# Gated stick-breaking attention block with pooling branch for prompt and sample rows

A Trainium2 kernel in Tile, and a series of changes to it. Each change is traced through the code, then its result is given.

The kernel normalises and transposes the input rows in two halves, stores them as a rounded high part and a low part (`hhi`, `hlo`), and projects them with three matmuls per contraction step in `proj`. For each head, `Stream` and `sample_stream` turn scores into stick-breaking weights with two sigmoids, a reversed product scan and a carry from block to block, then transpose the weights and multiply them with the values. Python generators interleave one head's attention with the next head's projection: `run` advances the generator with the smallest share done, and `settle` traces deferred closures when the virtual `clock` passes their time. Keys and values of the first half are spilled to DRAM and reloaded in the second half. Tile derives the waits between engines from the tile accesses, and each tag's `bufs` bounds how many of its tiles are live.

## The inputs

The reference program's inputs, by name, type and shape:

~~~text
x_prompt: float32 [1, 2048, 1024]
x_sample: float32 [1, 64, 1024]
cache_k: float32 [1, 1, 4096, 8, 128]
cache_v: float32 [1, 1, 4096, 8, 128]
state_pool: float32 [1, 1, 15, 1024]
norm_g: float32 [1, 1024]
w_in: float32 [1, 1024, 8192]
w_pool: float32 [1, 4, 256, 256]
pool_scale: float32 [1, 1024]
w_br_a: float32 [1, 1024, 1024]
w_br_b: float32 [1, 1024, 1024]
w_out: float32 [1, 1024, 1024]
final_g: float32 [1024]
~~~

## The kernel

This version passes the check below. Parts that the changes do not touch are left out, as marked.

~~~python
from contextlib import ExitStack
import concourse.bass as bass
import concourse.tile as tile
from concourse import bass_utils, mybir
from concourse.masks import make_identity
from concourse._compat import with_exitstack
F32 = mybir.dt.float32
F32R = mybir.dt.float32r
AF = mybir.ActivationFunctionType
ALU = mybir.AluOpType
PSUM = bass.MemoryType.PSUM
DRAM = bass.MemoryType.DRAM
P = 128
D = 1024
KT = D // P
H = 8
DH = 128
SEQ = 2048
DEC = 64
PAST = 4096
RA = SEQ // 2 + DEC
RB = SEQ // 2
R = SEQ + DEC
WINDOWS = (2, 4, 8, 16)
BUF = 15
EPS = 1e-6
SCALE = DH ** -0.5
NEG = -1e30
OFF_Q, OFF_K, OFF_V, OFF_GA, OFF_U, OFF_GB, OFF_M = (i * 1024 for i in range(7))
GROUPS_A = ((0, 512), (512, 256), (768, 320))
GROUPS_B = ((0, 512), (512, 512))
FINE_A = ((0, 256), (256, 256), (512, 256), (768, 320))
FINE_B = ((0, 256), (256, 256), (512, 256), (768, 256))
NR = 352
WFORMS = ("b11", "b21", "t2", "t1", "t3", "b22", "t4")
# ... lines 36 to 42 left out
):
    nc = tc.nc
    E = mybir.EngineType
# ... lines 46 to 51 left out
    dram = ctx.enter_context(tc.tile_pool(name="dram", bufs=1, space=DRAM))
    aT_d = dram.tile([D, R], F32, name="aT_d")
    bT_d = dram.tile([D, R], F32, name="bT_d")
    gb_d = dram.tile([D, R], F32, name="gb_d")
    sm_d = dram.tile([2 * D, R], F32, name="sm_d")
    mp_d = dram.tile([D, R], F32, name="mp_d")
    m_d = dram.tile([D, R], F32, name="m_d")
    tw_d = dram.tile([3, 4, D // 2, D // 2], F32, name="tw_d")
    const = ctx.enter_context(tc.tile_pool(name="const", bufs=1))
    ident = const.tile([P, P], F32, name="ident")
    make_identity(nc, ident)
    identr = const.tile([P, P], F32R, name="identr")
    rstd = const.tile([P, 17], F32, name="rstd")
    def split(hi, lo, src, eng=None):
        if eng == "v":
            nc.vector.tensor_copy(hi, src)
        else:
            nc.scalar.copy(hi, src)
        (nc.gpsimd if eng == "g" else nc.vector).tensor_tensor(lo, src, hi.bitcast(F32), op=ALU.subtract)
# ... lines 71 to 79 left out
    def row_tile(half, i):
        if half == 0 and i == 8:
            return xs, DEC
        r0 = half * 1024 + i * P
        return xp[r0:r0 + P], P
    clock = [0.0]
    waiting = []
    def mm_ns(n):
        return max(107.0, n * 0.4167)
    def defer(delay, fn):
        waiting.append((clock[0] + delay, fn))
    def settle(final=False):
        due = True
        while due:
            due = [w for w in waiting if final or w[0] <= clock[0]]
            for w in due:
                waiting.remove(w)
                clock[0] += w[1]() or 0.0
    def run(*gens):
        gens = [[g, t, 0.0] for g, t in gens if g is not None]
        while gens:
            g = min(gens, key=lambda x: x[2] / x[1])
            try:
                ns = next(g[0])
                g[2] += ns
                clock[0] += ns
            except StopIteration:
                gens.remove(g)
            settle()
    def chain(*gs):
        for g in gs:
            yield from g
    def take(gen, ns):
        t = 0.0
        while t < ns:
            try:
                d = next(gen)
            except StopIteration:
                return
            t += d
            yield d
    with ExitStack() as front:
        pool = front.enter_context(tc.tile_pool(name="front", bufs=1, side="left"))
        psum = front.enter_context(tc.tile_pool(name="fpsum", bufs=2, space=PSUM))
        sidex = ExitStack()
        side = sidex.enter_context(tc.tile_pool(name="side", bufs=1, side="right"))
        attx = ExitStack()
        attp = attx.enter_context(tc.tile_pool(name="attp", bufs=1, side="right"))
        def stage(name):
            return side.tile([P, 528], F32, name=name, tag="st", bufs=4)
        def outgoing(name):
            return pool.tile([P, 512], F32, name=name, tag="out", bufs=3)
        mask2 = side.tile([P, DEC], F32R, name="mask2")
        ident2 = side.tile([P, DEC], F32, name="ident2")
        pscale = side.tile([P, KT], F32, name="pscale")
        icnt = side.tile([P, 16], F32, name="icnt")
        hist = side.tile([P, KT, BUF], F32, name="hist")
        shist = side.tile([P, KT, BUF], F32, name="shist")
        ss = pool.tile([P, 17], F32, name="ss")
        sq = [pool.tile([P, 17], F32, name=f"sq{i}") for i in range(2)]
        nc.vector.memset(ss, 1.0)
        nc.scalar.activation(sq[0], ss, AF.Sqrt)
        hhi = pool.tile([P, KT, RA], F32R, name="hhi")
        hlo = pool.tile([P, KT, RA], F32R, name="hlo")
        def square_sum(c, b, m, xt):
            jk = attp.tile([P, 528], F32, name="jk", tag="be", bufs=8)
            acc = pool.tile([P, 1], F32, name="acc", tag="acc", bufs=4)
            nc.scalar.activation(jk[0:m, 0:512], xt[0:m, 0:512], AF.Square,
                                 accum_out=ss[0:m, c:c + 1] if b == 0 else acc[0:m])
            if b == 1:
                nc.vector.tensor_tensor(ss[0:m, c:c + 1], ss[0:m, c:c + 1], acc[0:m], op=ALU.add)
        def root(c0, n):
            rsqrt_of_mean(rstd[:, c0:c0 + n], ss[:, c0:c0 + n], [t[:, c0:c0 + n] for t in sq])
        def load_x(half, i, b, t):
            src, m = row_tile(half, i)
            nc.sync.dma_start(t[0:m, 0:512], src[:, b * 512:(b + 1) * 512])
            return m
        def gain_row():
            ones = side.tile([P, P], F32, name="ones", tag="sgs", bufs=2)
            nc.gpsimd.memset(ones[0:1], 1.0)
            row = attp.tile([P, 2, 512], F32, name="g_row", tag="v", bufs=4)
            nc.sync.dma_start(row[0:1], norm_g[0:1].rearrange("o (b c) -> o b c", b=2))
            return ones, row
        def spread_gain(ones, row):
            for b in range(2):
                gain0.append(psum.tile([P, 512], F32, name="att"))
                nc.tensor.matmul(gain0[b], ones[0:1], row[0:1, b], start=True, stop=True)
        def normalise(half, i, b, m, xt, gain):
            c = half * 9 + i
            x = xt[0:m, 0:512]
            nc.vector.scalar_tensor_tensor(x, x, rstd[0:m, c:c + 1], gain[b][0:m, 0:512],
                                           op0=ALU.mult, op1=ALU.mult)
        def turned_h(m, xt, name="tr"):
            tr = psum.tile([P, 512], F32, name=name)
            trv = tr.rearrange("p (j r) -> p j r", j=4)
            for j in range(4):
                nc.tensor.transpose(trv[:, j, 0:m], xt[0:m, j * P:(j + 1) * P], ident[0:m, 0:m])
            return trv[:, :, 0:m]
        def block_h(t, i, b, m):
            return t[:, b * 4:b * 4 + 4, i * P:i * P + m]
        def transposed_h(i, b, m, xt):
            split(block_h(hhi, i, b, m), block_h(hlo, i, b, m), turned_h(m, xt))
            return 436.0
        x0 = {}
        gain0 = []
        def rows0(i):
            return DEC if i == 8 else P
        def fetch_x0(i, bs=(0, 1)):
            for b in bs:
                if i < 4:
                    xt = attp.tile([P, 512], F32, name="xt", tag=("khi", "klo")[b], bufs=4)
                elif i < 6:
                    xt = attp.tile([P, 512], F32, name="xt", tag=("kraw", "vraw")[b], bufs=2)
                else:
                    if b == 0:
                        x0[i] = attp.tile([P, 2, 512], F32, name="xt2", tag="v", bufs=4)
                    xt = x0[i][:, b]
                load_x(0, i, b, xt)
                x0[i, b] = xt
        def squares_x0(i):
            for b in range(2):
                square_sum(i, b, rows0(i), x0[i, b])
        def normalise_x0(i):
            for b in range(2):
                normalise(0, i, b, rows0(i), x0[i, b], gain0)
        def stats1():
            for i in range(8):
                for b in range(2):
                    xt = stage("xs")
                    load_x(1, i, b, xt)
                    square_sum(9 + i, b, P, xt)
                yield 1.0
            root(9, 8)
        x1 = {}
        gain1 = []
        def fetch_x1(i):
            for b in range(2):
                x1[i, b] = attp.tile([P, 528], F32, name="xb", tag="be", bufs=8)
                load_x(1, i, b, x1[i, b])
        def ready_x1(i):
            for b in range(2):
                normalise(1, i, b, P, x1[i, b], gain1)
        def prepare_h1():
            for b in range(2):
                gain1.append(attp.tile([P, 513], F32, name="g_bc", tag="om", bufs=3))
                nc.sync.dma_start(gain1[b][:, 0:512], norm_g[0:1, b * 512:(b + 1) * 512].broadcast_to([P, 512]))
            for i in range(4):
                fetch_x1(i)
            ready_x1(0)
        def build_h1(i0, i1):
            for i in range(i0, i1):
                if i < 7:
                    ready_x1(i + 1)
                for b in range(2):
                    yield transposed_h(i, b, P, x1[i, b])
                if i < 4:
                    fetch_x1(i + 4)
        def raw_w(col, k, spare=False):
            if spare:
                raw = attp.tile([P, 513], F32, name="raws", tag="om", bufs=3)[:, 0:512].rearrange("p (k c) -> p k c", k=4)
            else:
                raw = pool.tile([P, 4, P], F32, name="raw", tag="raw", bufs=3)
            nc.sync.dma_start(raw, win[:, col:col + P].rearrange("(k p) c -> p k c", p=P)[:, k:k + 4, :])
            return raw
        def form_w(spare=False):
            if spare:
                return [attp.tile([P, KT, P], F32R, name=nm, tag="a", bufs=2) for nm in ("wqhi", "wqlo")]
            return [pool.tile([P, KT, P], F32R, name=nm, tag=nm, bufs=2) for nm in ("whi", "wlo")]
        def load_w(col, eng=None, spare=False):
            whi, wlo = form_w(spare)
            for k in range(0, KT, 4):
                split(whi[:, k:k + 4], wlo[:, k:k + 4], raw_w(col, k), eng)
            return whi, wlo
        def proj(groups, slabs, eng=None, ws=()):
            ws = list(ws) + [load_w(col, eng, n == 2) for n, (col, _) in enumerate(slabs) if n >= len(ws)]
            for g, (c0, n) in enumerate(groups):
                for (whi, wlo), (_, evac) in zip(ws, slabs):
                    ps = psum.tile([P, 512], F32, name="pj")
                    for k in range(KT):
                        nc.tensor.matmul(ps[:, 0:n], whi[:, k], hhi[:, k, c0:c0 + n], start=k == 0, stop=False)
                        nc.tensor.matmul(ps[:, 0:n], whi[:, k], hlo[:, k, c0:c0 + n], start=False, stop=False)
                        nc.tensor.matmul(ps[:, 0:n], wlo[:, k], hhi[:, k, c0:c0 + n], start=False, stop=k == KT - 1)
                        if k == KT - 1:
                            evac(g, c0, n, ps)
                        if k % 2:
                            yield 6 * mm_ns(n)
        def groups_of(half):
            return GROUPS_A if half == 0 else GROUPS_B
        def slab_ns(half):
            return 24 * sum(mm_ns(n) for _, n in groups_of(half))
        def gate_evac(half, dst, row, silu):
            def evac(g, c0, n, ps):
                s = outgoing("sgm")
# ... lines 273 to 278 left out
        def merge_gate(half, c):
            return (OFF_M + c * P, gate_evac(half, sm_d, c * P, False))
        def branch_gate(half, c):
            return (OFF_GB + c * P, gate_evac(half, gb_d, c * P, True))
        def pool_group(half, gi):
# ... lines 284 to 286 left out
            wraw = pool.tile([P, 2, 256], F32, name="wraw", tag="raw", bufs=3)
            nc.sync.dma_start(wraw, w_pool[0, gi].rearrange("(k p) c -> p k c", p=P))
            wphi = side.tile([P, 2, 256], F32R, name="wphi")
            wplo = side.tile([P, 2, 256], F32R, name="wplo")
            split(wphi, wplo, wraw)
            def pooled(hi, lo, t0, n, ext, start):
                cur, width = ext, 1
                while width < w:
                    nxt = side.tile([P, 528], F32, name=f"s{2 * width}")
# ... lines 296 to 308 left out
            def evac_u(s):
                c = gi * 2 + s
                def evac(g, c0, n, ps):
                    hi = side.tile([P, 512], F32R, name="phi", tag="qhi", bufs=3)
                    lo = side.tile([P, 512], F32R, name="plo", tag="qlo", bufs=3)
# ... lines 314 to 333 left out
                    if s == 1:
                        for t in range(2):
                            row, r0 = (gi * 2 + t) * P, half * RA + c0
                            gates[t, g] = attp.tile([P, 528], F32, name="gbl", tag="be", bufs=8)
# ... lines 338 to 341 left out
            def mapped(g, c0, n, s):
                r0 = half * RA + c0
                c = gi * 2 + s
                pb = psum.tile([P, 512], F32, name="z")
# ... lines 346 to 357 left out
        def tail_out(c, src, dst):
            tr = psum.tile([P, 512], F32, name="tr")
            nc.tensor.transpose(tr[0:BUF, 0:P], src, ident)
            t = side.tile([P, P], F32, name="tl", tag="sgs", bufs=2)
# ... lines 362 to 364 left out
        def constants():
            nc.vector.tensor_copy(identr, ident)
            mtmp = side.tile([P, P], F32, name="mtmp", tag="sgs", bufs=2)
            nc.gpsimd.memset(mtmp, 0.0)
            nc.gpsimd.affine_select(out=mtmp, in_=mtmp, compare_op=ALU.is_gt, fill=NEG, base=0,
                                    pattern=[[-1, P]], channel_multiplier=1)
            for src, dst in ((mtmp, mask2), (ident, ident2)):
                nc.vector.tensor_copy(dst[0:DEC], src[0:DEC, 0:DEC])
                nc.vector.tensor_copy(dst[DEC:P], src[DEC:P, DEC:P])
            for i in range(16):
                nc.gpsimd.memset(icnt[:, i:i + 1], 1.0 / (i + 1))
        def load_state():
# ... lines 377 to 381 left out
            def turned():
                tr = psum.tile([P, 512], F32, name="tr")
# ... lines 384 to 391 left out
        sq_d = [dram.tile([P, DEC], F32, name=f"sq_d{i}") for i in range(H)]
        sg_d = [dram.tile([P, DEC], F32, name=f"sg_d{i}") for i in range(H)]
        sk_d = [dram.tile([P, DEC], F32, name=f"sk_d{i}") for i in range(H)]
        sv_d = [dram.tile([DEC, P], F32, name=f"sv_d{i}") for i in range(H)]
        def kchunk():
            return (attp.tile([P, 512], F32R, name="khi", tag="khi", bufs=4),
                    attp.tile([P, 512], F32R, name="klo", tag="klo", bufs=4))
        def vchunk():
            t = attp.tile([P, 2, 512], F32R, name="v", tag="v", bufs=4)
            return t[:, 0], t[:, 1]
        def natural(src, rows, dst):
            tr = psum.tile([P, 512], F32, name="tr")
            nt = (rows + P - 1) // P
            m = min(rows, P)
            for j in range(nt):
                nc.tensor.transpose(tr[0:m, j * P:(j + 1) * P], src[:, j * m:(j + 1) * m], ident)
            nat = outgoing("nat")
            nc.scalar.copy(nat[0:m, 0:nt * P], tr[0:m, 0:nt * P])
            for t in dst:
                nc.sync.dma_start(t.rearrange("(j p) d -> p j d", p=m),
                                    nat[0:m, 0:nt * P].rearrange("p (j d) -> p j d", d=P))
            return nat
        def later_rows(src, dst):
            def rows():
                natural(src, DEC, dst)
                return 107.0
            defer(2500, rows)
        def head_proj(half, hd, fine=False, ws=()):
            groups = groups_of(half)
            col = hd * P
            out = {"k": {}, "v": {}, "q": {}, "g": {}}
            c0h = half * 2
            def staged(g, c0, n, ps):
                st = stage("kst")
                nc.scalar.copy(st[:, 0:n], ps[:, 0:n])
                return st, min(n, 1024 - c0), c0 // 512, c0 % 512
            def spill(kind, c, o, src):
                if half == 0:
                    if o == 0:
                        kvd[kind, hd, c] = dram.tile([P, 512], F32, name=f"{kind}d{hd}_{c}")
                    n = src.shape[-1]
                    nc.sync.dma_start(kvd[kind, hd, c][:, o:o + n], src)
            def evac_k(g, c0, n, ps):
# ... lines 435 to 437 left out
                khi, klo = out["k"][c0h + c]
                split(khi[:, o:o + npr], klo[:, o:o + npr], st[:, 0:npr], "v")
                spill("k", c, o, st[:, 0:npr])
                if npr < n:
                    nc.sync.dma_start(sk_d[hd], st[:, npr:n])
                def rows():
                    r0 = half * 1024 + c0
                    natural(st[:, 0:npr], npr, [kp[r0:r0 + npr, hd, :]])
                    if npr < n:
                        later_rows(st[:, npr:n], [ksm[:, hd, :]])
                    return npr * 0.85
                defer(6500 if fine else 2500, rows)
            def evac_v(g, c0, n, ps):
                st, npr, c, o = staged(g, c0, n, ps)
                if o == 0:
                    out["v"][c0h + c] = vchunk()
                vhi, vlo = out["v"][c0h + c]
                def rows():
                    r0 = half * 1024 + c0
                    nat = natural(st[:, 0:npr], npr, [vp[r0:r0 + npr, hd, :]])
                    split(vhi[:, o:o + npr], vlo[:, o:o + npr], nat[:, 0:npr], "v" if fine else None)
                    spill("v", c, o, nat[:, 0:npr])
                    if npr < n:
                        later_rows(st[:, npr:n], [vsm[:, hd, :], sv_d[hd]])
                    return npr * 0.85
                defer(6500 if fine else 2500, rows)
            def evac_q(g, c0, n, ps):
                npr = min(n, 1024 - c0)
                blk, b0 = c0h + c0 // 512, c0 % 512
                if b0 == 0:
                    out["q"][blk] = (side.tile([P, 512], F32R, name="qhi", tag="qhi", bufs=3),
                                     side.tile([P, 512], F32R, name="qlo", tag="qlo", bufs=3))
                qhi, qlo = out["q"][blk]
                split(qhi[:, b0:b0 + npr], qlo[:, b0:b0 + npr], ps[:, 0:npr])
                if npr < n:
                    t = side.tile([P, P], F32, name="qsm", tag="sgs", bufs=2)
                    nc.scalar.copy(t[:, 0:DEC], ps[:, npr:n])
                    nc.sync.dma_start(sq_d[hd], t[:, 0:DEC])
            def evac_g(g, c0, n, ps):
                npr = min(n, 1024 - c0)
                blk, b0 = c0h + c0 // 512, c0 % 512
                if b0 == 0:
                    turn[0] += 1
                    out["g"][blk] = side.tile([P, 528], F32, name="sga", tag=f"s{2 << turn[0] % 4}")
                t = out["g"][blk][:, b0:b0 + npr]
                nc.scalar.activation(t, ps[:, 0:npr], AF.Sigmoid)
                nc.vector.tensor_tensor(t, ps[:, 0:npr], t, op=ALU.mult)
                if npr < n:
                    t = side.tile([P, P], F32, name="gsm", tag="sgs", bufs=2)
                    nc.scalar.activation(t[:, 0:DEC], ps[:, npr:n], AF.Sigmoid)
                    nc.vector.tensor_tensor(t[:, 0:DEC], ps[:, npr:n], t[:, 0:DEC], op=ALU.mult)
                    nc.sync.dma_start(sg_d[hd], t[:, 0:DEC])
            if fine:
                yield from proj(FINE_B if half else FINE_A,
                                [(OFF_K + col, evac_k), (OFF_V + col, evac_v), (OFF_Q + col, evac_q)], None if half else "g", ws)
            else:
                yield from proj(groups, [(OFF_K + col, evac_k)])
                yield from proj(groups, [(OFF_V + col, evac_v)])
                yield from proj(groups, [(OFF_Q + col, evac_q)])
            yield from proj(groups, [(OFF_GA + col, evac_g)])
            heads[half, hd] = out
        def strictly_causal(t, fill):
            nc.gpsimd.affine_select(out=t, in_=t, compare_op=ALU.is_gt, fill=fill, base=0,
                                    pattern=[[-1, P]], channel_multiplier=1)
        def complements(carry):
            om = attp.tile([P, 513], F32, name="om", tag="om", bufs=3)
            if carry is None:
                nc.gpsimd.memset(om[:, 512:513], 1.0)
            else:
                nc.gpsimd.tensor_copy(om[:, 512:513], carry)
            return om
        def weights_of_block(z, off, om, diag=False, be=None, ahead=None):
            if be is None:
                be = attp.tile([P, 528], F32, name="be", tag="be", bufs=8)
            nc.scalar.activation(om[:, off:512], z[:, off:512], AF.Sigmoid, scale=-SCALE)
            nc.scalar.activation(be[:, off:512], z[:, off:512], AF.Sigmoid, scale=SCALE)
            if diag:
                strictly_causal(om[:, 384:512], 1.0)
                strictly_causal(be[:, 384:512], 0.0)
            if ahead is not None:
                ahead()
            rev = om[:, off:513][:, ::-1]
            nc.vector.tensor_tensor_scan(rev, rev, rev, 1.0, op0=ALU.mult, op1=ALU.bypass)
            nxt = attp.tile([P, 1], F32, name="carry", tag="carry", bufs=10)
            nc.gpsimd.tensor_copy(nxt, om[:, off:off + 1])
            nc.vector.tensor_tensor(be[:, off:512], be[:, off:512], om[:, off + 1:513], op=ALU.mult)
            return be, nxt
        def split_weights():
            t = attp.tile([P, 2, 512], F32R, name="a", tag="a", bufs=2)
            return t[:, 0], t[:, 1]
        class Stream:
            def __init__(self, half):
                self.half = half
                self.units = [(hd, qb, c, i) for hd in range(H) for qb in (2 * half + 1, 2 * half)
                              for c in range(qb, -1, -1) for i in range(4)]
                self.n = 0
                self.be = {}
                self.carry = {}
                self.split = {}
                self.om = None
            def head_ns(self, hd):
                return sum((3 * mm_ns(P * (i + 1)) + (4 - i) * 109 + 3 * mm_ns(P * (4 - i)) if c == qb else 1732.0)
                           + self.lead(n) for n, (h_, qb, c, i) in enumerate(self.units) if h_ == hd)
            def lead(self, n):
                return 1500.0 if n < 4 else 0.0
            def complements(self, n):
                _, qb, c, i = self.units[n]
                return complements(None if c == qb else self.carry[i])
            def prepare(self, n):
                self.om = self.complements(n) if n < len(self.units) else None
            def scores(self, n):
                hd, qb, c, i = self.units[n]
                out = heads[self.half, hd]
                diag = c == qb
                for cc in range(2 * self.half - 1, -1, -1):
                    if cc in out["k"]:
                        continue
                    for kind, chunk in (("k", kchunk), ("v", vchunk)):
                        raw = attp.tile([P, 512], F32, name=f"{kind}back", tag=f"{kind}raw", bufs=2)
                        nc.sync.dma_start(raw, kvd[kind, hd, cc])
                        out[kind][cc] = chunk()
                        split(*out[kind][cc], raw)
                khi, klo = out["k"][c]
                qhi, qlo = out["q"][qb]
                m = P * (i + 1) if diag else 512
                off = 512 - m
                z = psum.tile([P, 512], F32, name="z")
                qs = slice(i * P, (i + 1) * P)
                nc.tensor.matmul(z[:, off:512], qhi[:, qs], khi[:, 0:m], start=True, stop=False)
                nc.tensor.matmul(z[:, off:512], qhi[:, qs], klo[:, 0:m], start=False, stop=False)
                nc.tensor.matmul(z[:, off:512], qlo[:, qs], khi[:, 0:m], start=False, stop=True)
                om = self.om or self.complements(n)
                be, self.carry[i] = weights_of_block(z, off, om, diag, ahead=lambda: self.prepare(n + 1))
                self.be[hd, qb, c, i] = (be, off)
                return 3 * mm_ns(m) + self.lead(n)
            def transposes(self, n):
                hd, qb, c, j = self.units[n]
                i0 = j if c == qb else 0
                tr = psum.tile([P, 512], F32, name="tr")
                for i in range(i0, 4):
                    be, off = self.be[hd, qb, c, i]
                    nc.tensor.transpose(tr[:, i * P:(i + 1) * P], be[:, off + j * P:off + (j + 1) * P], ident)
                ahi, alo = self.split[n] = split_weights()
                s = slice(i0 * P, 512)
                split(ahi[:, s], alo[:, s], tr[:, s])
                return 109.0 * (4 - i0)
            def products(self, n):
# ... lines 585 to 588 left out
                if first:
                    self.acc = psum.tile([P, 512], F32, name="att")
# ... lines 591 to 613 left out
        def sample_stream():
            units = [(hp, c) for hp in range(H // 2) for c in range(PAST // 512, -1, -1)]
            NEW = PAST // 512
            st = {}
            qs, gs, accs, carry = {}, {}, {}, {}
            def keys(n):
# ... lines 620 to 622 left out
                if c == NEW:
                    t = attp.tile([P, 2, 2, DEC], F32, name="sin", bufs=1)
# ... lines 625 to 627 left out
                    gs[hp] = attp.tile([P, 2, DEC], F32, name="sgin", bufs=2)
                    for hh in range(2):
                        nc.sync.dma_start(gs[hp][:, hh, :], sg_d[2 * hp + hh])
                    q2 = [attp.tile([P, 2, P], F32R, name=nm, bufs=1) for nm in ("q2", "q2h")]
# ... lines 632 to 643 left out
                for e in range(2):
                    raw = attp.tile([P, 2, 2 * P], F32, name="kraw", bufs=2)
# ... lines 646 to 648 left out
                for hh in range(2):
                    tr = psum.tile([P, 512], F32, name="tr")
# ... lines 651 to 656 left out
            def scores(n):
                hp, c = units[n]
                hs = slice(2 * hp, 2 * hp + 2)
                new = c == NEW
                m = DEC if new else 512
                off = 512 - m
                ks = st[n]
                q2, q2h = qs[hp]
                be = attp.tile([P, 528], F32, name="be", tag="be", bufs=8)
                for hh in range(2):
                    khi, klo = ks[hh]
                    z = psum.tile([P, 512], F32, name="z")
                    nc.tensor.matmul(z[:, off:512], q2[:, hh, :], khi[:, 0:m], start=True, stop=False)
                    nc.tensor.matmul(z[:, off:512], q2h[:, hh, :], klo[:, 0:m], start=False, stop=not new)
                    if new:
                        nc.tensor.matmul(z[:, off:512], identr, mask2, start=False, stop=True)
                    own = slice(hh * DEC, (hh + 1) * DEC)
                    nc.scalar.copy(be[own, off:512], z[P - DEC - hh * DEC:P - hh * DEC, off:512])
                    nc.vector.tensor_tensor(be[own, off:512], z[own, off:512], be[own, off:512], op=ALU.add)
                be, carry[0] = weights_of_block(be, off, complements(None if new else carry[0]), be=be)
                vs = []
                for e in range(1 if new else 2):
                    raw = attp.tile([P, 2, 2 * P], F32, name="vraw", bufs=2)
                    v = attp.tile([P, 2, 2, 2, P], F32R, name="v2", tag="v", bufs=4)
                    rv = raw.rearrange("p j (h d) -> p j h d", h=2)
                    if new:
                        for hh in range(2):
                            nc.sync.dma_start(raw[0:DEC, 0, hh * P:(hh + 1) * P], sv_d[2 * hp + hh])
                        split(v[0:DEC, 0, :, 0, :], v[0:DEC, 0, :, 1, :], rv[0:DEC, 0])
                    else:
                        r0 = c * 512 + e * 256
                        nc.sync.dma_start(raw, cv[r0:r0 + 256, hs, :].rearrange("(j p) h d -> p j (h d)", p=P))
                        split(v[:, :, :, 0, :], v[:, :, :, 1, :], rv)
                    vs.append(v)
                st[n] = (be, off, vs)
                return 4 * mm_ns(m) + (107 if new else 0)
            def transposes(n):
                hp, c = units[n]
                be, off, vs = st[n]
                m = DEC if c == NEW else P
                nt = (512 - off) // m
                tr = psum.tile([P, 512], F32, name="tr")
                for j in range(nt):
                    nc.tensor.transpose(tr[0:m, j * P:(j + 1) * P], be[:, off + j * m:off + (j + 1) * m], ident)
                a = attp.tile([P, 4, 2, 2, DEC], F32R, name="a2", tag="a", bufs=2)
                split(a[0:m, 0:nt, :, 0, :], a[0:m, 0:nt, :, 1, :],
                      tr[0:m, 0:nt * P].rearrange("p (j h q) -> p j h q", j=nt, h=2))
                st[n] = (a, vs, m, nt)
                return nt * 109.0
            def products(n):
                hp, c = units[n]
                a, vs, m, nt = st.pop(n)
                if c == NEW:
                    accs[0] = psum.tile([P, 512], F32, name="att")
# ... lines 711 to 717 left out
                if c == 0:
                    parts = []
                    for hh in range(2):
                        o = side.tile([P, P], F32, name="as", tag="sgs", bufs=2)
# ... lines 722 to 724 left out
                    def done():
                        tr = psum.tile([P, 512], F32, name="tr")
# ... lines 727 to 747 left out
        SAMPLE_NS = 32 * 3070.0 + 4 * 1500.0
        def heads_phase(half, first):
            att = Stream(half)
            pns = 4 * slab_ns(half)
            run((first, pns))
            for hd in range(H - 1):
                run((att.steps(hd), att.head_ns(hd)), (head_proj(half, hd + 1), pns),
                    (stats1(), 8.0) if half == 0 and hd == 2 else (None, 0))
                if half == 0 and hd == 2:
                    load_state()
            settle(True)
            return chain(att.steps(H - 1), att.steps(None)), att.head_ns(H - 1) + 6000.0
        fine_ns = 3 * 24 * mm_ns(256)
        with tc.manual_schedule(engines={E.Activation, E.DVE, E.SP}):
            ws = [form_w(), form_w(), form_w(True)]
            raws = {}
            def raw0(n, k):
                raws[n, k] = raw_w((OFF_K, OFF_V, OFF_Q)[n], k, 2 * n + k // 4 > 2)
            def split0(n, k):
                split(*(t[:, k:k + 4] for t in ws[n]), raws.pop((n, k)), "g")
# ... lines 768 to 779 left out
            spread_gain(*row)
            def turns(i, name="tr"):
                return [turned_h(rows0(i), x0[i, b], name) for b in range(2)]
            def hi(i, b, tr):
                nc.scalar.copy(block_h(hhi, i, b, rows0(i)), tr)
            def lo(i, b, tr):
                nc.vector.tensor_tensor(block_h(hlo, i, b, rows0(i)), tr, block_h(hhi, i, b, rows0(i)).bitcast(F32),
                                        op=ALU.subtract)
            def turn_x0(i, name="tr"):
                for b, tr in enumerate(turns(i, name)):
                    hi(i, b, tr)
                    lo(i, b, tr)
                clock[0] += 872.0
# ... lines 793 to 812 left out
            def go(n):
                run((take(first, n * 6 * mm_ns(256) - 1.0), 1.0))
            for g, tiles in enumerate(((2, 3), (4, 5), (6, 7, 8))):
# ... lines 816 to 834 left out
                for i in tiles[1:]:
                    turn_x0(i)
            run((take(first, 72 * mm_ns(320) - 1.0), 1.0))
        tail_att, tail_ns = heads_phase(0, first)
        pns = slab_ns(0)
        run((tail_att, tail_ns), (chain(*[proj(GROUPS_A, [branch_gate(0, c)]) for c in range(2)]), 2 * pns))
        rest = []
        for g in range(4):
            rest += [proj(GROUPS_A, [branch_gate(0, c)]) for c in (2 * g, 2 * g + 1) if c > 1]
            rest.append(proj(GROUPS_A, [merge_gate(0, 3 * g)]))
            rest.append(pool_group(0, g))
            rest += [proj(GROUPS_A, [merge_gate(0, 3 * g + i)]) for i in (1, 2)]
        rest += [proj(GROUPS_A, [merge_gate(0, c)]) for c in range(12, 2 * KT - 2)]
        run((sample_stream(), SAMPLE_NS), (chain(*rest), 28.0 * pns))
        fin = proj(GROUPS_A, [merge_gate(0, c) for c in (2 * KT - 2, 2 * KT - 1)])
        run((take(fin, 48 * mm_ns(512) - 1), 1.0))
        prepare_h1()
        run((fin, 2 * 24 * (mm_ns(256) + mm_ns(320))), (build_h1(0, 4), 8 * 436.0))
        settle(True)
        first = head_proj(1, 0, True)
        run((take(first, 2 * fine_ns - 1), 2 * fine_ns), (build_h1(4, 8), 8 * 436.0))
        tail_att, tail_ns = heads_phase(1, first)
# ... lines 857 to 867 left out
        wright = ctx.enter_context(tc.tile_pool(name="wright", bufs=1, side="right"))
        rform = ctx.enter_context(tc.tile_pool(name="rform", bufs=1, side="right"))
        wpool = {nm: wright for nm in WFORMS[:4]}
        weights = (w_br_a[0], w_br_b[0], w_out[0])
        def kept_tile(name):
            return rform.tile([P, 2, NR], F32, name=name, tag="kept", bufs=4)
        def differences(t):
            return ((0, t["b11"], t["b12"], t["b11"]), (2, t["b12"], t["b22"], t["b12"]),
                    (1, t["b22"], t["b22"], t["b11"]), (3, t["b21"], t["b21"], t["b22"]))
# ... lines 877 to 886 left out
        def sums_step(i, k):
            t = {}
            for h in range(2):
                r = h * 512 + k * P
                raw = wright.tile([P, 2, 512], F32, name="wraw", bufs=2)
# ... lines 892 to 894 left out
            def compute():
                for j, out, x, y in differences(t):
                    nc.vector.tensor_tensor(out, x, y, op=ALU.subtract)
                    nc.gpsimd.dma_start(tw_d[i, j, k * P:(k + 1) * P, :], out)
            return compute
        def pinned(ins, pin):
            if pin:
                tc.keep_in_program_order(ins)
        def form_half(i, nm, k, pin=False):
# ... lines 904 to 908 left out
            raw = wright.tile([P, 2, 512], F32, name="wraw", bufs=2)
            pinned(nc.sync.dma_start(raw, src[k * P:(k + 2) * P].rearrange("(k p) c -> p k c", p=P)), pin)
            def halves():
                if k == 0:
                    wf[i, nm] = [wpool[nm].tile([P, 4, 512], F32R, name=f"{nm}{part}") for part in ("hi", "lo")]
# ... lines 914 to 926 left out
        def row_form():
            return [rform.tile([P, 4, NR], F32R, name=nm, bufs=2) for nm in ("rhi", "rlo")]
        wf, rf = {}, {}
        def before_closing():
            yield from weight_sums(0)
            yield from weight_sums(1)
            for p in range(2):
                hi, lo = rf[p] = row_form()
                for k in (0, 2):
                    raw = wright.tile([P, 2, 512], F32, name="wraw", bufs=2)
# ... lines 937 to 944 left out
    wleft = ctx.enter_context(tc.tile_pool(name="wleft", bufs=1, side="left"))
    wpool.update((nm, wleft) for nm in WFORMS[4:])
    def product(ps, stat, mov, first, cols, rows):
        for k in range(4):
            nc.tensor.matmul(ps, stat[0][:, k, cols], mov[0][:, k, rows], start=first and k == 0, stop=False,
# ... lines 950 to 954 left out
    bpsum = ctx.enter_context(tc.tile_pool(name="bpsum", bufs=2, space=PSUM))
# ... lines 956 to 964 left out
    def fetch(n, halves=(0, 1)):
        r0 = pairs[n][0]
        for h in halves:
            t = pool.tile([P, 4, 256], F32, name=("mt", "mb")[h], bufs=1 + h)
            merged.setdefault(n, {})[h] = t
            nc.sync.dma_start(t, m_d[h * 512:(h + 1) * 512, r0:r0 + 256].rearrange("(k p) r -> p k r", p=P))
    def residual(src, m):
        xt = pool.tile([P, D], F32, name="xo", bufs=4)
        nc.sync.dma_start(xt[0:m], src)
        return xt
    def residuals(n):
        r = pairs[n][1]
        return [residual(xp[r + i * P:r + (i + 1) * P], P) for i in range(2)]
    def blocks(n):
        top, bot = merged[n][0], merged[n][1]
        return top[:, :, 0:P], bot[:, :, 0:P], top[:, :, P:], bot[:, :, P:]
# ... lines 981 to 986 left out
    def out_a(n):
        r11, r12, r21, r22 = blocks(n)
        group(n, ("a11", "a12"), (r11, r12))
    def sum_tile(name):
        t = gates.tile([P, 2, NR], F32, name=name, tag="mp", bufs=3)
        return t.rearrange("p a b -> p (a b)")[:, 0:512].rearrange("p (k c) -> p k c", k=4)
    def kept_block(name):
        return kept_tile(name).rearrange("p a b -> p (a b)")[:, 0:512].rearrange("p (k c) -> p k c", k=4)
# ... lines 995 to 1012 left out
    def out_b(n):
        out_sums(n, sum_tile)
        out_his(n)
        out_los(n)
    def out_c(n):
        group(n, ("s3", "s4"), s34.pop(n))
    def out_d(n):
        t = wright.tile([P, 2, 512], F32R, name="a22", tag="wraw", bufs=2)
        of[n, "a22"] = [t[:, j].rearrange("p (k c) -> p k c", k=4) for j in range(2)]
        split(*of[n, "a22"], blocks(n)[3])
    with tc.manual_schedule(engines={E.PE, E.DVE, E.Activation, E.SP}):
        gates = ctx.enter_context(tc.tile_pool(name="gates", bufs=1, side="left"))
        rowx = ExitStack()
        rowp = rowx.enter_context(tc.tile_pool(name="rowp", bufs=1, side="left"))
# ... lines 1027 to 1030 left out
        def load_rows(s, nm):
# ... lines 1032 to 1034 left out
            raws[nm] = rowp.tile([P, 4, NR], F32, name=nm)
            r0 = (2 * t + a) * NR
            nc.sync.dma_start(raws[nm], src[b * 512:(b + 1) * 512, r0:r0 + NR].rearrange("(k p) r -> p k r", p=P))
        def sum3():
            raws["s3"] = rowp.tile([P, 4, NR], F32, name="s3")
            nc.vector.tensor_tensor(raws["s3"], raws["r11"], raws["r21"], op=ALU.subtract)
        def sum12():
            nc.vector.tensor_tensor(raws["r21"], raws["r21"], raws["r22"], op=ALU.add)
            nc.vector.tensor_tensor(raws["r11"], raws["r21"], raws["r11"], op=ALU.subtract)
        def sum4():
            nc.vector.tensor_tensor(raws["r12"], raws["r12"], raws["r11"], op=ALU.subtract)
        def make(s):
            if s < len(order):
                rf[s] = row_form()
                split(rf[s][0], rf[s][1], raws[("r11", "r12", "r11", "r21", "s3", "r12", "r22")[order[s][2]]])
        def where(n):
            i, t, a, c = leave[n]
            return i, c, slice((2 * t + a) * NR, (2 * t + a + 1) * NR)
        def load_gate(n):
            if n < len(leave):
                i, c, rs = where(n)
                sgs_[n] = gates.tile([P, 2, NR], F32, name="sg", bufs=5)
                r0 = i * D + c * P
                nc.sync.dma_start(sgs_[n], sm_d[r0:r0 + 2 * P, rs].rearrange("(j p) r -> p j r", p=P))
        def load_other(n):
            if n < len(leave) and leave[n][0]:
                i, c, rs = where(n)
                mps[n] = gates.tile([P, 2, NR], F32, name="mp", bufs=3)
# ... lines 1063 to 1108 left out
        for s, (i, t, p) in enumerate(order):
            r = rf.pop(s)
            more = s - p + 7 < len(order)
            for cc in range(2):
                if p == 0:
                    xs_[cc] = bpsum.tile([P, 2, 512], F32, name="x")
                elif p in (1, 3):
                    ys_[cc] = bpsum.tile([P, 2, 512], F32, name="y")
# ... lines 1117 to 1154 left out
                if not more and (p, cc) == (4, 1):
                    rowx.close()
                    pool = ctx.enter_context(tc.tile_pool(name="back", bufs=1, side="left"))
# ... lines 1158 to 1166 left out
        def norm_sums(i):
            xt, m, _ = done[i]
            for b in range(2):
                jk = pool.tile([P, 512], F32, name="bjk")
                nc.scalar.activation(jk[0:m], xt[0:m, b * 512:(b + 1) * 512], AF.Square,
                                     accum_out=acc[b][0:m, i:i + 1])
        def norm_root(n=2, m=P):
            nc.vector.tensor_tensor(acc[0][0:m, 0:n], acc[0][0:m, 0:n], acc[1][0:m, 0:n], op=ALU.add)
            nc.vector.tensor_scalar(acc[2][0:m, 0:n], acc[0][0:m, 0:n], 1.0 / D, EPS, op0=ALU.mult, op1=ALU.add)
            nc.scalar.activation(acc[3][0:m, 0:n], acc[2][0:m, 0:n], AF.Sqrt)
# ... lines 1177 to 1199 left out
        def add_late():
            while late:
                xt, bs, other = late.pop(0)
                nc.vector.tensor_tensor(xt[:, bs], xt[:, bs], other, op=ALU.add)
        late = []
        def accumulator(nm):
            return bpsum.tile([P, 2, 512], F32, name=nm)[:, 0]
        for n, (_, r) in enumerate(pairs):
# ... lines 1208 to 1229 left out
            else:
                tail = [pool.tile([P, 4, 256], F32, name=nm, bufs=b) for nm, b in (("mt", 1), ("mb", 2))]
# ... lines 1232 to 1241 left out
            if n == 0:
# ... lines 1243 to 1246 left out
                acc = [pool.tile([P, 2], F32, name=f"acc{i}") for i in range(5)]
                for b in range(2):
                    t = gates.tile([P, 2, NR], F32, name="fg_bc", tag="sg", bufs=5)
# ... lines 1250 to 1298 left out
_INS = ['x_prompt', 'x_sample', 'cache_k', 'cache_v', 'state_pool', 'norm_g', 'w_in', 'w_pool',
        'pool_scale', 'w_br_a', 'w_br_b', 'w_out', 'final_g']
_OUTS = [((1, SEQ, D), 'float32'), ((1, DEC, D), 'float32'),
         ((1, 1, SEQ, H, DH), 'float32'), ((1, 1, SEQ, H, DH), 'float32'), ((1, 1, BUF, D), 'float32'),
         ((1, 1, DEC, H, DH), 'float32'), ((1, 1, DEC, H, DH), 'float32'), ((1, 1, BUF, D), 'float32')]
def kernel(**inputs):
# ... lines 1305 to 1311 left out
    for name in _INS:
        a = _np.ascontiguousarray(inputs[name])
        arrays[f"in_{name}_dram"] = a
        args.append(nc.dram_tensor(f"in_{name}_dram", a.shape, _mybir.dt.from_np(a.dtype), kind="ExternalInput").ap())
    for i, (shape, dtype) in enumerate(_OUTS):
        dt = _mybir.dt.from_np(_np.dtype(dtype))
        args.append(nc.dram_tensor(f"out_{i}_dram", shape, dt, kind="ExternalOutput").ap())
# ... lines 1319 to 1324 left out
~~~

## The check

Each version is built for the chip and then run in the instruction-level simulator with its race detector on. The run must end, and the outputs must be finite and agree with the reference within bounds. A version can fail by a data race (a PSUM bank conflict among them), a semaphore race, a deadlock, NaN or inf, wrong values, a read of memory that it has not written, or a refusal by the build. The simulator fills memory that was never written with NaN and refuses most reads of bytes that still belong to an earlier tile. Tile gives a tile its slot at its first write; tiles of one tag take their slots in the order in which the code first writes them, while other ready work may be reordered; a deadlock over slots is found when the kernel is built.

## Change 1, to the kernel above

This one passes the check and is taken as given; a later change starts from it.

~~~diff
--- before.py
+++ after.py
@@ -455,7 +455,7 @@
                 def rows():
                     r0 = half * 1024 + c0
                     nat = natural(st[:, 0:npr], npr, [vp[r0:r0 + npr, hd, :]])
-                    split(vhi[:, o:o + npr], vlo[:, o:o + npr], nat[:, 0:npr], "v" if fine else None)
+                    split(vhi[:, o:o + npr], vlo[:, o:o + npr], nat[:, 0:npr], "v")
                     spill("v", c, o, nat[:, 0:npr])
                     if npr < n:
                         later_rows(st[:, npr:n], [vsm[:, hd, :], sv_d[hd]])
~~~

## Change 2, to the kernel above

~~~diff
--- before.py
+++ after.py
@@ -89,12 +89,9 @@
     def defer(delay, fn):
         waiting.append((clock[0] + delay, fn))
     def settle(final=False):
-        due = True
-        while due:
-            due = [w for w in waiting if final or w[0] <= clock[0]]
-            for w in due:
-                waiting.remove(w)
-                clock[0] += w[1]() or 0.0
+        for w in [w for w in waiting if final or w[0] <= clock[0]]:
+            waiting.remove(w)
+            clock[0] += w[1]() or 0.0
     def run(*gens):
         gens = [[g, t, 0.0] for g, t in gens if g is not None]
         while gens:
~~~

The change makes `settle` take one snapshot of the due entries in `waiting` and run those, instead of repeating until none is due. Two things are to be checked: whether every closure that `later_rows` defers during a `settle` call still runs before `sample_stream` reads `sv_d`, and whether the `st` tile it reads still owns its slot when it runs.

`later_rows` adds its entry from inside `rows`, due at `clock[0] + 2500`, and `run` calls `settle()` after every `next`. An entry missing from one snapshot is tested again one step later. `npr < n` holds only for group (768, 320) of half 0, where `npr` is 256. After that value group an ordinary head still yields its query and gate slabs, each 24 × 453.7 = 10,889 ns, against delays of 2,500 + 2,500 ns. The fine head still yields 3,200 ns of queries and 10,889 ns of gates against 6,500 + 2,500 ns. Each closure is therefore traced before `sample_stream()` starts, and its DMA into `sv_d` precedes the read.

`stage` gives tag `st` four slots. The closure's transpose of `st[:, npr:n]` is an accessor of that tile, and Tile's release depends on all accessors, so the slot stays with `st` until it ends. The closure needs one `tr` slot and one `out` slot but no new `st` slot. A later `st` tile waits for the closure, and the closure waits for no later `st` tile.

Verdict: it passes the check.

Result: the version passed the check.

## Change 3, on top of change 1

~~~diff
--- before.py
+++ after.py
@@ -549,14 +549,18 @@
                 hd, qb, c, i = self.units[n]
                 out = heads[self.half, hd]
                 diag = c == qb
-                for cc in range(2 * self.half - 1, -1, -1):
-                    if cc in out["k"]:
-                        continue
-                    for kind, chunk in (("k", kchunk), ("v", vchunk)):
-                        raw = attp.tile([P, 512], F32, name=f"{kind}back", tag=f"{kind}raw", bufs=2)
-                        nc.sync.dma_start(raw, kvd[kind, hd, cc])
-                        out[kind][cc] = chunk()
-                        split(*out[kind][cc], raw)
+                if c == 2 * self.half + 1 and i == 0:
+                    self.back = {}
+                    for cc in range(2 * self.half - 1, -1, -1):
+                        for kind in ("k", "v"):
+                            raw = attp.tile([P, 512], F32, name=f"{kind}back", tag=f"{kind}raw", bufs=2)
+                            nc.sync.dma_start(raw, kvd[kind, hd, cc])
+                            self.back[kind, cc] = raw
+                if i % 2 == 0 and c - 1 < 2 * self.half:
+                    kind, chunk = (("k", kchunk), ("v", vchunk))[i // 2]
+                    if (kind, c - 1) in self.back:
+                        out[kind][c - 1] = chunk()
+                        split(*out[kind][c - 1], self.back.pop((kind, c - 1)))
                 khi, klo = out["k"][c]
                 qhi, qlo = out["q"][qb]
                 m = P * (i + 1) if diag else 512
~~~

The change loads a head's spilled keys and values into `self.back` at its first unit and splits each chunk during the block before its use. Two things are to be checked: whether every `kchunk()` and `vchunk()` tile can get a slot in the new write order beside the next head's `head_proj`, and whether `out["k"][c]` and `out["v"][c]` are filled before each unit reads them.

Tags `khi` and `klo` have four slots. In half 1 a head needs four key chunks: 2 and 3 from `evac_k`, 1 and 0 from DRAM. The new condition puts chunk 1's first write at unit 4 (`c` = 2, `i` = 0) and chunk 0's at unit 8 (`c` = 1, `i` = 0). Head 1's `head_proj` runs beside head 0, and its two `evac_k` calls follow 3 and 7 of its 32 yields, 9.4% and 21.9% of `pns`. The lines of `steps` are left out; taking the first block's transposes before unit 8, as the eight `be` slots suggest, unit 8 follows eight scores (10,322 ns) and those transposes (1,090 ns) out of 49,868 ns, or at least 22.9%. Both chunks of head 1 come first.

Chunk 3 is released after units 0–3. The four slots then hold head 0's chunks 2 and 1 and head 1's chunks 2 and 3, and chunk 0 waits. Units 12–15 read chunk 0, so their `z` tiles cannot be written. Tag `z` is first written in code order, so units 16–23, the last readers of chunks 2 and 1, wait behind them, and head 1's units too. No slot returns.

The dictionary entries of the reloaded chunks are each set one block before their first use.

Verdict: it deadlocks.

Result: the version deadlocked.

~~~text
DeadlockException: Deadlock detected!
Tile vback_15718 (needed by I-15719, InstDMACopy from kernel.py::557) is waiting for a slot of tag 'vraw' of pool 'attp' (bufs=2); all of that tag's slots are held by vback_14686, vback_14690.
Tile kback_14688 (needed by I-14689, InstDMACopy from kernel.py::557) is waiting for a slot of tag 'kraw' of pool 'attp' (bufs=2); all of that tag's slots are held by kback_13705, kback_14684.
Tile khi_13979 (needed by I-13981, InstTensorCopy from kernel.py::69) is waiting for a slot of tag 'khi' (without tag= or offset=, a tile's tag is its name) of pool 'attp' (bufs=4); all of that tag's slots are held by khi_13211, khi_13799, khi_13835, khi_13920.
[cut]
~~~

## Change 4, on top of change 2

~~~diff
--- before.py
+++ after.py
@@ -452,11 +452,11 @@
                 def rows():
                     r0 = half * 1024 + c0
                     nat = natural(st[:, 0:npr], npr, [vp[r0:r0 + npr, hd, :]])
-                    split(vhi[:, o:o + npr], vlo[:, o:o + npr], nat[:, 0:npr], "v" if fine else None)
+                    split(vhi[:, o:o + npr], vlo[:, o:o + npr], nat[:, 0:npr], "v")
                     spill("v", c, o, nat[:, 0:npr])
                     if npr < n:
-                        later_rows(st[:, npr:n], [vsm[:, hd, :], sv_d[hd]])
-                    return npr * 0.85
+                        natural(st[:, npr:n], DEC, [vsm[:, hd, :], sv_d[hd]])
+                    return n * 0.85
                 defer(6500 if fine else 2500, rows)
             def evac_q(g, c0, n, ps):
                 npr = min(n, 1024 - c0)
@@ -486,7 +486,7 @@
                     nc.sync.dma_start(sg_d[hd], t[:, 0:DEC])
             if fine:
                 yield from proj(FINE_B if half else FINE_A,
-                                [(OFF_K + col, evac_k), (OFF_V + col, evac_v), (OFF_Q + col, evac_q)], None if half else "g", ws)
+                                [(OFF_K + col, evac_k), (OFF_V + col, evac_v), (OFF_Q + col, evac_q)], "g", ws)
             else:
                 yield from proj(groups, [(OFF_K + col, evac_k)])
                 yield from proj(groups, [(OFF_V + col, evac_v)])
@@ -496,23 +496,19 @@
         def strictly_causal(t, fill):
             nc.gpsimd.affine_select(out=t, in_=t, compare_op=ALU.is_gt, fill=fill, base=0,
                                     pattern=[[-1, P]], channel_multiplier=1)
-        def complements(carry):
+        def weights_of_block(z, off, carry, diag=False, be=None):
+            if be is None:
+                be = attp.tile([P, 528], F32, name="be", tag="be", bufs=8)
             om = attp.tile([P, 513], F32, name="om", tag="om", bufs=3)
+            nc.scalar.activation(om[:, off:512], z[:, off:512], AF.Sigmoid, scale=-SCALE)
+            nc.scalar.activation(be[:, off:512], z[:, off:512], AF.Sigmoid, scale=SCALE)
             if carry is None:
                 nc.gpsimd.memset(om[:, 512:513], 1.0)
             else:
                 nc.gpsimd.tensor_copy(om[:, 512:513], carry)
-            return om
-        def weights_of_block(z, off, om, diag=False, be=None, ahead=None):
-            if be is None:
-                be = attp.tile([P, 528], F32, name="be", tag="be", bufs=8)
-            nc.scalar.activation(om[:, off:512], z[:, off:512], AF.Sigmoid, scale=-SCALE)
-            nc.scalar.activation(be[:, off:512], z[:, off:512], AF.Sigmoid, scale=SCALE)
             if diag:
                 strictly_causal(om[:, 384:512], 1.0)
                 strictly_causal(be[:, 384:512], 0.0)
-            if ahead is not None:
-                ahead()
             rev = om[:, off:513][:, ::-1]
             nc.vector.tensor_tensor_scan(rev, rev, rev, 1.0, op0=ALU.mult, op1=ALU.bypass)
             nxt = attp.tile([P, 1], F32, name="carry", tag="carry", bufs=10)
@@ -563,10 +559,9 @@
                 nc.tensor.matmul(z[:, off:512], qhi[:, qs], khi[:, 0:m], start=True, stop=False)
                 nc.tensor.matmul(z[:, off:512], qhi[:, qs], klo[:, 0:m], start=False, stop=False)
                 nc.tensor.matmul(z[:, off:512], qlo[:, qs], khi[:, 0:m], start=False, stop=True)
-                om = self.om or self.complements(n)
-                be, self.carry[i] = weights_of_block(z, off, om, diag, ahead=lambda: self.prepare(n + 1))
+                be, self.carry[i] = weights_of_block(z, off, None if diag else self.carry[i], diag)
                 self.be[hd, qb, c, i] = (be, off)
-                return 3 * mm_ns(m) + self.lead(n)
+                return 3 * mm_ns(m)
             def transposes(self, n):
                 hd, qb, c, j = self.units[n]
                 i0 = j if c == qb else 0
@@ -670,7 +665,7 @@
                     own = slice(hh * DEC, (hh + 1) * DEC)
                     nc.scalar.copy(be[own, off:512], z[P - DEC - hh * DEC:P - hh * DEC, off:512])
                     nc.vector.tensor_tensor(be[own, off:512], z[own, off:512], be[own, off:512], op=ALU.add)
-                be, carry[0] = weights_of_block(be, off, complements(None if new else carry[0]), be=be)
+                be, carry[0] = weights_of_block(be, off, None if new else carry[0], be=be)
                 vs = []
                 for e in range(1 if new else 2):
                     raw = attp.tile([P, 2, 2 * P], F32, name="vraw", bufs=2)
~~~

The change allocates `om` and copies the carry inside `weights_of_block`, transposes sample value rows directly in `evac_v`, and changes the engines of two splits. Two things are to be checked: whether `om[:, 512:513]` holds 1.0 or the preceding block's carry when `tensor_tensor_scan` reads it, and whether `st[:, npr:n]` is still owned when the second `natural` call reads it.

One sigmoid writes `om[:, off:512]`, and GpSimd writes column 512: a `memset` to 1.0 when `carry is None`, else a copy of `carry`. `tensor_tensor_scan` reads `om[:, off:513]` reversed and is traced after these writers, so Tile makes it wait for each. `scores` passes None if `diag`, else `self.carry[i]`, which the same `i` of the preceding block stored four units earlier. At most five carries are live at once, against ten slots. `sample_stream` passes None at `NEW`, else the carry of the preceding `c`. `om` is last read inside the same call, so its three slots keep turning over.

`staged` writes `st[:, 0:n]` with one `nc.scalar.copy`, and both `natural` calls stand in one closure. Tile's release of `st` depends on all accessors, the second call's transpose of `st[:, 256:320]` included. That call takes one of two `tr` slots and a second of three `out` slots, and no new `st` slot, so nothing it needs waits on `st`. The changed splits read `nat` and `raw`, both in SBUF, so Vector and GpSimd can reach them.

Verdict: it passes the check.

Result: the version passed the check.

## Change 5, on top of change 4

~~~diff
--- before.py
+++ after.py
@@ -154,13 +154,16 @@
         def gain_row():
             ones = side.tile([P, P], F32, name="ones", tag="sgs", bufs=2)
             nc.gpsimd.memset(ones[0:1], 1.0)
-            row = attp.tile([P, 2, 512], F32, name="g_row", tag="v", bufs=4)
+            row = attp.tile([P, 2, 512], F32, name="g_row", tag="a", bufs=2)
             nc.sync.dma_start(row[0:1], norm_g[0:1].rearrange("o (b c) -> o b c", b=2))
             return ones, row
-        def spread_gain(ones, row):
+        def norm_gain(row=None):
+            ones, row = row or gain_row()
+            g = []
             for b in range(2):
-                gain0.append(psum.tile([P, 512], F32, name="att"))
-                nc.tensor.matmul(gain0[b], ones[0:1], row[0:1, b], start=True, stop=True)
+                g.append(psum.tile([P, 512], F32, name="att"))
+                nc.tensor.matmul(g[b], ones[0:1], row[0:1, b], start=True, stop=True)
+            return g
         def normalise(half, i, b, m, xt, gain):
             c = half * 9 + i
             x = xt[0:m, 0:512]
@@ -207,30 +210,14 @@
                     square_sum(9 + i, b, P, xt)
                 yield 1.0
             root(9, 8)
-        x1 = {}
-        gain1 = []
-        def fetch_x1(i):
-            for b in range(2):
-                x1[i, b] = attp.tile([P, 528], F32, name="xb", tag="be", bufs=8)
-                load_x(1, i, b, x1[i, b])
-        def ready_x1(i):
-            for b in range(2):
-                normalise(1, i, b, P, x1[i, b], gain1)
-        def prepare_h1():
-            for b in range(2):
-                gain1.append(attp.tile([P, 513], F32, name="g_bc", tag="om", bufs=3))
-                nc.sync.dma_start(gain1[b][:, 0:512], norm_g[0:1, b * 512:(b + 1) * 512].broadcast_to([P, 512]))
-            for i in range(4):
-                fetch_x1(i)
-            ready_x1(0)
         def build_h1(i0, i1):
+            gain = norm_gain()
             for i in range(i0, i1):
-                if i < 7:
-                    ready_x1(i + 1)
                 for b in range(2):
-                    yield transposed_h(i, b, P, x1[i, b])
-                if i < 4:
-                    fetch_x1(i + 4)
+                    xt = attp.tile([P, 528], F32, name="xb", tag="be", bufs=8)
+                    load_x(1, i, b, xt)
+                    normalise(1, i, b, P, xt, gain)
+                    yield transposed_h(i, b, P, xt)
         def raw_w(col, k, spare=False):
             if spare:
                 raw = attp.tile([P, 513], F32, name="raws", tag="om", bufs=3)[:, 0:512].rearrange("p (k c) -> p k c", k=4)
@@ -408,11 +395,6 @@
                 nc.sync.dma_start(t.rearrange("(j p) d -> p j d", p=m),
                                     nat[0:m, 0:nt * P].rearrange("p (j d) -> p j d", d=P))
             return nat
-        def later_rows(src, dst):
-            def rows():
-                natural(src, DEC, dst)
-                return 107.0
-            defer(2500, rows)
         def head_proj(half, hd, fine=False, ws=()):
             groups = groups_of(half)
             col = hd * P
@@ -441,8 +423,8 @@
                     r0 = half * 1024 + c0
                     natural(st[:, 0:npr], npr, [kp[r0:r0 + npr, hd, :]])
                     if npr < n:
-                        later_rows(st[:, npr:n], [ksm[:, hd, :]])
-                    return npr * 0.85
+                        natural(st[:, npr:n], DEC, [ksm[:, hd, :]])
+                    return n * 0.85
                 defer(6500 if fine else 2500, rows)
             def evac_v(g, c0, n, ps):
                 st, npr, c, o = staged(g, c0, n, ps)
@@ -527,17 +509,10 @@
                 self.be = {}
                 self.carry = {}
                 self.split = {}
-                self.om = None
+                self.att = {}
             def head_ns(self, hd):
-                return sum((3 * mm_ns(P * (i + 1)) + (4 - i) * 109 + 3 * mm_ns(P * (4 - i)) if c == qb else 1732.0)
-                           + self.lead(n) for n, (h_, qb, c, i) in enumerate(self.units) if h_ == hd)
-            def lead(self, n):
-                return 1500.0 if n < 4 else 0.0
-            def complements(self, n):
-                _, qb, c, i = self.units[n]
-                return complements(None if c == qb else self.carry[i])
-            def prepare(self, n):
-                self.om = self.complements(n) if n < len(self.units) else None
+                return sum(3 * mm_ns(P * (i + 1)) + (4 - i) * 109 + 3 * mm_ns(P * (4 - i)) if c == qb else 1732.0
+                           for h_, qb, c, i in self.units if h_ == hd)
             def scores(self, n):
                 hd, qb, c, i = self.units[n]
                 out = heads[self.half, hd]
@@ -549,7 +524,7 @@
                         raw = attp.tile([P, 512], F32, name=f"{kind}back", tag=f"{kind}raw", bufs=2)
                         nc.sync.dma_start(raw, kvd[kind, hd, cc])
                         out[kind][cc] = chunk()
-                        split(*out[kind][cc], raw)
+                        split(*out[kind][cc], raw, "g")
                 khi, klo = out["k"][c]
                 qhi, qlo = out["q"][qb]
                 m = P * (i + 1) if diag else 512
@@ -769,7 +744,7 @@
                 raw0(n, k)
             for i in range(4, 9):
                 fetch_x0(i)
-            spread_gain(*row)
+            gain0.extend(norm_gain(row))
             def turns(i, name="tr"):
                 return [turned_h(rows0(i), x0[i, b], name) for b in range(2)]
             def hi(i, b, tr):
@@ -840,7 +815,6 @@
         run((sample_stream(), SAMPLE_NS), (chain(*rest), 28.0 * pns))
         fin = proj(GROUPS_A, [merge_gate(0, c) for c in (2 * KT - 2, 2 * KT - 1)])
         run((take(fin, 48 * mm_ns(512) - 1), 1.0))
-        prepare_h1()
         run((fin, 2 * 24 * (mm_ns(256) + mm_ns(320))), (build_h1(0, 4), 8 * 436.0))
         settle(True)
         first = head_proj(1, 0, True)
~~~

The change replaces `prepare_h1` with a `norm_gain` call in each `build_h1`, moves `g_row` to tag `a`, transposes sample key rows directly, and splits reloaded chunks with "g". Two things are to be checked: whether the PSUM `gain` tiles of tag `att` are released before later accumulators need them, and whether `g_row` can get a slot of tag `a` beside `wqhi` and `wqlo`.

`norm_gain` writes two `g` tiles of tag `att`, which has two slots in `fpsum`. Their readers are the `normalise` calls of one `build_h1`. The pair of `build_h1(0, 4)` is last read at `i` = 3, traced before `first = head_proj(1, 0, True)`, and attention's `self.acc` comes after both builds. The `att` slots return.

Tag `a` has two slots. In `run((take(first, 2 * fine_ns - 1), 2 * fine_ns), (build_h1(4, 8), 8 * 436.0))` both shares start at zero, so `first` steps first. With `ws=()`, `proj` calls `load_w` three times before any matmul, and the third writes `wqhi` and `wqlo`: both slots. Then `build_h1(4, 8)` calls `gain_row`, whose `g_row` needs a third.

`wqhi` and `wqlo` are last read by the query matmuls of groups (512, 256) and (768, 256), traced after `take` has stopped `first` at two groups. Those read columns 512–1023 of `hhi`, which `transposed_h` writes for `i` = 4 to 7 from rows normalised with `gain`. `gain` is the matmul on `g_row`, and `g_row` waits for `wqhi` or `wqlo`. The circle is closed.

Verdict: it deadlocks.

Result: the version deadlocked.

~~~text
DeadlockException: Deadlock detected!
Tile kback_14694 (needed by I-14695, InstDMACopy from kernel.py::525) is waiting for a slot of tag 'kraw' of pool 'attp' (bufs=2); all of that tag's slots are held by kback_13713, kback_13724.
Tile vback_14700 (needed by I-14701, InstDMACopy from kernel.py::525) is waiting for a slot of tag 'vraw' of pool 'attp' (bufs=2); all of that tag's slots are held by vback_13719, vback_13730.
Tile g_row_13170 (needed by I-13171, InstDMACopy from kernel.py::158) is waiting for a slot of tag 'a' of pool 'attp' (bufs=2); all of that tag's slots are held by wqhi_13151, wqlo_13152.
Tile whi_13633 (needed by I-13637, InstTensorCopy from kernel.py::69) is waiting for a slot of tag 'whi' (without tag= or offset=, a tile's tag is its name) of pool 'front' (bufs=2); all of that tag's slots are held by whi_13131, whi_13141.
[cut]
~~~
